# A change to a kernel

A Trainium2 kernel in raw Bass. Each change is traced through the code before it is run; then its result is given, and at the end why.

## The inputs

From the reference program:

~~~python
D_MODEL = 1024
BATCH = 1
SEQ = 1024
DEPTH = 2
DEC_BATCH = 8
DEC_SEQ = 8
PAST_LEN = 4096
PAGE_SIZE = 128
HEAD_DIM = 64
GMLP_HEADS = 8
GMLP_WIDTH = GMLP_HEADS * HEAD_DIM
CHUNK = 128
ATTN_HEADS = 8
KV_HEADS = 2
GQA_GROUP = ATTN_HEADS // KV_HEADS
ATTN_WIDTH = ATTN_HEADS * HEAD_DIM
KV_WIDTH = KV_HEADS * HEAD_DIM
WINDOW = 128
ROPE_THETA = 10000.0
MIX_WIDTH = GMLP_WIDTH + ATTN_WIDTH
IN_WIDTH = 2 * GMLP_WIDTH + ATTN_WIDTH + 2 * KV_WIDTH
D_FF = 2816
CONV_WIDTH = 3
LN_EPS = 1e-5
DEEPNORM_ALPHA = (2.0 * DEPTH) ** 0.25
DEEPNORM_BETA = (8.0 * DEPTH) ** -0.25
NEG_INF = -1e30
kernel_name = "hybrid_gmlp_swa_sink_convffn_deepnorm_step"
_drawn_inputs = setup_inputs
def setup_inputs(seed: int = 0) -> dict:
    key = jax.random.key(seed)
    ks = jax.random.split(key, 24)
    def nrm(k, shape, scale):
        return jax.random.normal(k, shape, jnp.float32) * scale
    return {
        "x_prompt": nrm(ks[0], (BATCH, SEQ, D_MODEL), 1.0),
        "x_sample": nrm(ks[1], (DEC_BATCH, DEC_SEQ, D_MODEL), 1.0),
        "cache_swa_k": nrm(ks[2], (DEPTH, DEC_BATCH, WINDOW, KV_HEADS, HEAD_DIM), 1.0),
        "cache_swa_v": nrm(ks[3], (DEPTH, DEC_BATCH, WINDOW, KV_HEADS, HEAD_DIM), 1.0),
        "cache_conv": nrm(ks[4], (DEPTH, DEC_BATCH, CONV_WIDTH - 1, 2 * D_FF), 1.0),
        "w_in": nrm(ks[5], (DEPTH, D_MODEL, IN_WIDTH), D_MODEL ** -0.5),
        "gmlp_ln_g": 1.0 + nrm(ks[6], (DEPTH, GMLP_HEADS, HEAD_DIM), 0.02),
        "gmlp_ln_b": nrm(ks[7], (DEPTH, GMLP_HEADS, HEAD_DIM), 0.02),
        "w_spatial": nrm(ks[8], (DEPTH, GMLP_HEADS, CHUNK, CHUNK), 0.5 * CHUNK ** -0.5),
        "b_spatial": 1.0 + nrm(ks[9], (DEPTH, GMLP_HEADS, CHUNK), 0.02),
        "attn_sinks": nrm(ks[10], (DEPTH, ATTN_HEADS), 0.5),
        "w_out": nrm(ks[11], (DEPTH, MIX_WIDTH, D_MODEL), MIX_WIDTH ** -0.5 * DEEPNORM_BETA),
        "ln1_g": 1.0 + nrm(ks[12], (DEPTH, D_MODEL), 0.02),
        "ln1_b": nrm(ks[13], (DEPTH, D_MODEL), 0.02),
        "w_up": nrm(ks[14], (DEPTH, D_MODEL, 2 * D_FF), D_MODEL ** -0.5),
        "conv_w": nrm(ks[15], (DEPTH, CONV_WIDTH, 2 * D_FF), CONV_WIDTH ** -0.5),
        "conv_b": nrm(ks[16], (DEPTH, 2 * D_FF), 0.02),
        "w_down": nrm(ks[17], (DEPTH, D_FF, D_MODEL), D_FF ** -0.5 * DEEPNORM_BETA),
        "ln2_g": 1.0 + nrm(ks[18], (DEPTH, D_MODEL), 0.02),
        "ln2_b": nrm(ks[19], (DEPTH, D_MODEL), 0.02),
    }
def setup_inputs(seed=0):
    import zlib
    import numpy as np
    out = dict(_drawn_inputs(seed))
    spreads = {}
    factors = {'gmlp_ln_g': 2.733,
     'gmlp_ln_b': 2.867,
     'b_spatial': 8.0,
     'attn_sinks': 8.0,
     'conv_b': 6.132}
    for name, (base, spread) in spreads.items():
        noise = np.random.default_rng([zlib.crc32(name.encode()), seed]).standard_normal(out[name].shape)
        drawn = base * np.exp(spread * noise) if base else spread * noise
        out[name] = __import__('jax').numpy.asarray(drawn.astype(out[name].dtype))
    for name, factor in factors.items():
        out[name] = (out[name] * factor).astype(out[name].dtype)
    return out
~~~

## The kernel

This version passes the check below. Parts that the changes do not touch are left out, as marked.

~~~python
from contextlib import ExitStack
import numpy as np
import concourse.bass as bass
from concourse import mybir
F32 = mybir.dt.float32
F32R = mybir.dt.float32r
ACT = mybir.ActivationFunctionType
ALU = mybir.AluOpType
AX = mybir.AxisListType
P = 128
D, SEQ, DEPTH, DB, DS = 1024, 1024, 2, 8, 8
HD, HEADS, KV, WINDOW, PAST = 64, 8, 2, 128, 4096
DFF = 2816
NS = DB * DS
T = SEQ + NS
KD = D // P
NB = SEQ // P
CH = [(0, 384), (384, 768), (768, T)]
CW = max(b - a for a, b in CH)
INT = 14
NZ = 10
OUTT = 3 * KD
# ... lines 23 to 26 left out
IN0, OUT0, UP0 = 0, INT, INT + OUTT
# ... lines 28 to 35 left out
SCALE = HD ** -0.5
NEG = -1e30
XS = 4
GM_V = 10
ZC = [2, 1, 2, 1, 2, 1, 1, 0]
ZAT = [2 + sum(ZC[:b]) for b in range(NB + 1)]
# ... lines 42 to 58 left out
        at = 1 if b == 0 else GM_V * (b - 1) + 5
    elif step == GM_V:
        at = GM_V * (b + 1) + (0 if last else 1)
    elif step <= 4 or last:
        at = GM_V * b + step
    else:
        at = GM_V * b + step + 1
    return n0 * GM_V + at
LAST_DOWN = [6, 7, 2, 3, 4, 5]
YBANK = [0, 6, 2, 4]
def out_bank(c, t):
# ... lines 70 to 76 stand in the diff
        base = 16512
        cursor = [base]
        def at(name, shape, off, dt=F32):
            return nc.alloc_sbuf_tensor_at(name, shape, dt, offset=off)
# ... lines 81 to 85 left out
        def new(name, shape, dt=F32):
            off = cursor[0]
            cursor[0] += size(shape)
            return at(name, shape, off, dt)
        xh = new("xh", [P, KD, T], F32R)
        xl = new("xl", [P, KD, T], F32R)
        h_off = cursor[0]
        hT = new("hT", [P, INT, T])
        wraw = [new(f"wraw{i}", [P, KD, 2 * P]) for i in range(2)]
        wh = [new(f"wh{i}", [P, KD, P], F32R) for i in range(2)]
        wl = [new(f"wl{i}", [P, KD, P], F32R) for i in range(2)]
        par = new("par", [P, UPT, 20])
        lnp = new("lnp", [P, 4 * KD])
# ... lines 99 to 105 stand in the diff
        sink8 = new("sink8", [P, 1])
        sinkb = new("sinkb", [P, HEADS])
        nsink = new("nsink", [P, HEADS])
        sinkp = new("sinkp", [P, 1])
        nsinkp = new("nsinkp", [P, 1])
        gst = new("gst", [P, 3, HEADS])
        ast = new("ast", [P, 6, HEADS])
        sst = new("sst", [P, 6, 4])
        epsT = new("epsT", [P, 1])
        f_off = cursor[0]
# ... lines 116 to 125 left out
        cosT = at("cosT", [P, T], a_off)
        sinT = at("sinT", [P, T], a_off + 4352)
# ... lines 128 to 133 left out
        swk = at("swk", [P, T], a_off + 8704)
        rows = at("rows", [32, UPT * P], f_off + 14336)
# ... lines 136 to 142 stand in the diff
        kraw = at("kraw", [P, DB, P], f_off)
        kcT = at("kcT", [P, DB, P + DS], f_off + 4096)
        vc = at("vc", [P, DB, P], f_off + 8448)
        Ss = at("Ss", [P, 4, P + DS], f_off + 12544)
        pTs = at("pTs", [P, 4, P], f_off + 14720)
        pTn = at("pTn", [DS, 4, P], f_off + 16768)
# ... lines 149 to 170 left out
        ps = ctx.enter_context(nc.psum_tensor("ps", [P, 8, 512], F32))
        def sem(name):
            return ctx.enter_context(nc.semaphore(name))
        S = {}
        def s(name):
            if name not in S:
                S[name] = sem(name)
            return S[name]
# ... lines 179 to 185 stand in the diff
            s(n)
        def isreg(v):
            return not isinstance(v, int)
        def turn(eng):
            eng.sem_inc(S["turn"], 1)
        def layers(eng, body):
# ... lines 192 to 197 stand in the diff
            if not isreg(j) and j < 2:
                sp.wait_ge(S["w_lo"], BEFORE + l * WT_ALL - 2 * (1 - j))
                turn(sp)
            else:
                sp.wait_ge(S["w_lo"], BEFORE + l * WT_ALL + 2 * j - 2)
                turn(sp)
        def raw_sem(j):
# ... lines 205 to 211 stand in the diff
            nc.sync.sem_inc(S[n], LN_BEFORE)
# ... lines 213 to 219 stand in the diff
                    .then_inc(raw_sem(0), 16)
            for b in range(NB + 1):
                if b >= XS:
                    sp.wait_ge(S["x_tr"], b - XS + 1)
                src = x_prompt[0, b * P:(b + 1) * P, :] if b < NB else x_sample.rearrange("b t d -> (b t) d")
                if b == XS:
                    first_pair(0)
                sp.dma_start(xin[b % XS][0:(P if b < NB else NS), :], src).then_inc(S[f"x_landed{b % XS}"], 16)
            def body(l):
                def out_pair(l, c, m):
                    j = INT // 2 + 4 * c + m
                    load_pair(sp, l, j)
                    dst, sm, cs = wraw[j % 2], raw_sem(j), slice(256 * m, 256 * m + 256)
                    sp.dma_start(dst[:, 0:4, :], w_out[l, 0:512, cs].rearrange("(k p) n -> p k n", p=P)).then_inc(sm, 16)
# ... lines 234 to 236 left out
                def pair_in(j):
                    load_pair(sp, l, j)
                    c = cols_in(j)
                    dst, sm = wraw[j % 2], raw_sem(j)
                    if c is not None:
                        sp.dma_start(dst[:], w_in[l, :, c:c + 256].rearrange("(k p) n -> p k n", p=P)).then_inc(sm, 16)
# ... lines 243 to 251 left out
                sp.wait_ge(S["dn_ev"], BEFORE + l * GR * DN)
# ... lines 253 to 264 left out
                for half in range(2):
                    src = b_spatial[l].rearrange("(j r) t -> r j t", r=2)[half]
                    sp.dma_start(bT[64 * half:64 * half + 64, :, :], src.partition_broadcast(64)).then_inc(pl, 16)
# ... lines 268 to 331 left out
                for cache, o in ((cache_k, o_ks), (cache_v, o_vs)):
                    sp.dma_start(o[l, :, 0:WINDOW - DS].rearrange("b s k d -> b s (k d)"),
                                 cache[l, :, DS:WINDOW].rearrange("b s k d -> b s (k d)")).then_inc(S["c_out"], 16)
# ... lines 335 to 347 left out
                def conv_rows(i):
                    sp.wait_ge(S["rows_ev"], (l * GR + i + 1) * 2)
                    turn(sp)
                    for n in range(2):
                        c0 = DFF * n + 256 * i
                        src = rowst[:, 2 * n:2 * n + 2, :].rearrange("r j p -> r (j p)")
                        sp.dma_start(o_cp[l, 0, :, rs(c0, 256)], src[0:2]).then_inc(S["rows_out"], 16)
                        sp.dma_start(o_cs[l, :, :, rs(c0, 256)].rearrange("b r f -> (b r) f"), src[2:18]).then_inc(S["rows_out"], 16)
# ... lines 356 to 371 left out
            for b in range(NB + 1):
                w = P if b < NB else NS
                sp.wait_ge(S[f"y_ev{b % 2}"], b // 2 + 1)
                dst = y_prompt[0, b * P:(b + 1) * P, :] if b < NB else y_sample.rearrange("b t d -> (b t) d")
                sp.dma_start(dst, ytok[b % 4][0:w, :]).then_inc(S[f"y_out{b % 4}"], 16)
# ... lines 377 to 379 left out
            sp.wait_ge(S["kv_out"], BEFORE + 32 * DEPTH)
            sp.wait_ge(S["c_out"], 32 * DEPTH)
            sp.wait_ge(S["s_out"], 256 * DEPTH)
            sp.wait_ge(S["rows_out"], BEFORE + 64 * GR * DEPTH)
        @block.gpsimd
# ... lines 385 to 390 stand in the diff
                pool.tensor_tensor(wl[slot % 2][:], wraw[par_][:, :, 128 * (slot % 2):128 * (slot % 2) + 128],
                                   wh[slot % 2][:].bitcast(F32), ALU.subtract).then_inc(S["w_lo"], 1)
            def ln_gain(l, w, c):
                a, b = CH[c]
                pool.wait_ge(S["ln_dve"], LN_BEFORE + dve_ln(l, w, c, 5))
                turn(pool)
# ... lines 397 to 403 left out
            def body(l):
                for j in range(2, 4):
                    lo(l, j, j % 4)
                pool.wait_ge(S["dn_ev"], BEFORE + l * GR * DN)
                pool.wait_ge(S["par_tr"], l + 1)
                turn(pool)
                pool.memset(BD[:], 0.0).then_inc(S["bd_zero"], 1)
                lo(l, 4, 0)
                pool.wait_ge(S["wt_ev"], l + 1)
                pool.wait_ge(S["bd_zero"], l + 1)
# ... lines 414 to 420 stand in the diff
                ln_gain(l, 0, 2)
                lo(l, UP0 + 2, (UP0 + 2) % 4)
                lo(l, UP0 + 3, (UP0 + 3) % 4)
                with pool.Fori(0, GR - 1) as i:
                    wd_lo(l, i, 0)
                    wd_lo(l, i, 1)
                    for sl in range(4):
                        lo(l, UP0 + 4 * (i + 1) + sl, (UP0 + sl) % 4)
# ... lines 429 to 438 left out
        def _(act):
# ... lines 440 to 447 left out
            def hi(l, j, slot, landed):
                act.wait_ge(S[f"w_landed{slot // 2}"], landed)
                act.wait_ge(S["gemm_done"], BEFORE + l * GD + filled(j - 1))
                act.activation(wh[slot % 2][:], wraw[slot // 2][:, :, 128 * (slot % 2):128 * (slot % 2) + 128],
                               ACT.Copy).then_inc(S["w_hi"], 1)
# ... lines 453 to 491 left out
            def m_hi(l, c):
                a, b = CH[c]
                if c == 0:
                    act.wait_ge(S["a_oev"], BEFORE + l * NB + 3)
                    act.wait_ge(S["gated"], (l + 1) * 2)
                if c == 1:
                    act.wait_ge(S["a_oev"], BEFORE + (l + 1) * NB)
                    act.wait_ge(S["s_act"], (l + 1) * 2)
                    act.wait_ge(S["s_pe"], (l + 1) * 5)
                    act.wait_ge(S["s_out"], 256 * (l + 1))
                    act.wait_ge(S["kv_out"], BEFORE + 32 * (l + 1))
                if c == 2:
                    act.wait_ge(S["gemm_done"], BEFORE + l * GD + 3 * INT + KD)
                act.activation(mh[c % 2][:, :, 0:b - a], mix[:, :, a:b], ACT.Copy).then_inc(S["m_hi"], 1)
            def body(l):
                def evac_in(p, c):
# ... lines 508 to 510 left out
                    act.wait_ge(S["gemm_done"], BEFORE + (l * GD + (2 * c + p + 1 if p < 2 else 3 * p + c + 1)))
                    e = act.activation(hT[:, t, a:b], ps[:, 3 * (p % 2) + c, 0:b - a], ACT.Gelu if t < 4 else ACT.Copy)
                    if c == 2:
                        e.then_inc(S["in_ev"], 1)
# ... lines 515 to 519 left out
                for b in range(NB + 1):
                    w = P if b < NB else NS
                    n = l * (NB + 1) + b
                    act.wait_ge(S["g_dve"], BEFORE + gm_at(l * (NB + 1), b, 4))
                    act.activation(sq[0:w, :], cb[0:w, :], ACT.Square).then_inc(S["g_act"], 1)
                    act.wait_ge(S["g_dve"], BEFORE + gm_at(l * (NB + 1), b, 5))
# ... lines 526 to 529 left out
                def zu_evac(u):
                    z, (a, b) = u // 3, CH[u % 3]
                    act.wait_ge(S["gemm_done"], BEFORE + l * GD + 3 * 10 + u + 1)
                    e = act.activation(hT[:, T_ZU + z, a:b], ps[:, u % 2, 0:b - a], ACT.Copy).then_inc(S["zu_ev"], 1)
# ... lines 534 to 540 left out
                zu_evac(1)
                act.wait_ge(S["gv_out"], 16 * (l + 1))
                def o_evac(b):
# ... lines 544 to 549 stand in the diff
                        if hf and b:
# ... lines 551 to 569 stand in the diff
                o_evac(NB - 1)
                for c in range(3):
                    for t in range(KD):
                        hi_static(l, OUT0 + KD * c + t + 2)
                        if c == 0 and t == 3:
                            act.wait_ge(S["s_dve"], l * 16 + 11)
                            for g in range(4):
                                act.activation(Ss[:, g, :], Ss[:, g, :], ACT.Exp, bias=sst[:, 1, g:g + 1], accum_out=sst[:, 3, g:g + 1])
                            act.activation(sst[:, 4, :], sst[:, 2, :], ACT.Exp).then_inc(S["s_act"], 1)
                        if c == 0 and t == 5:
                            act.wait_ge(S["s_pe"], l * 5 + 5)
                            act.activation(hT[:, T_Q:T_Q + 4, SEQ:T], ps[:, 6, 0:4 * NS].rearrange("p (j q) -> p j q", q=NS), ACT.Copy)\
                                .then_inc(S["s_act"], 1)
# ... lines 583 to 598 left out
                def up_evac(i, sl):
# ... lines 600 to 603 left out
                    for c, (a, b) in enumerate(CH):
                        early = not isreg(i) and i == 0 and sl < 2
                        act.wait_ge(S["gemm_done"], BEFORE + (gd0 + 2 * c + sl + 1 if early else gd0 + 12 * i + 3 * sl + c + 1))
# ... lines 607 to 614 left out
                def wd_hi(i, f):
                    act.wait_ge(S["wd_landed"], 16 * (l * FT + 2 * i + f + 1))
                    act.wait_ge(S["dn_pe"], BEFORE + (l * GR + i) * DN)
                    act.activation(wdh[:, f, :], wdraw[:], ACT.Copy).then_inc(S["wd_hi"], 1)
# ... lines 619 to 622 left out
                def tail_evac(c):
# ... lines 624 to 627 left out
                    act.wait_ge(S["gemm_done"], BEFORE + l * GD + GD - 2 + c)
# ... lines 629 to 635 left out
                def tail_hi(c):
# ... lines 637 to 641 left out
                    act.activation(ah[:, 1, a:b], hg[1][:, a:b], ACT.Copy).then_inc(S["tail_hi" if c < 2 else "act_hi"], 1)
# ... lines 643 to 673 left out
            for b in range(NB + 1):
                w = P if b < NB else NS
                bk = 2 * (b % 2)
                act.wait_ge(S["x_tr"], b + 1)
                src = ps[:, bk:bk + 2, :].rearrange("p b (k t) -> p (b k) t", t=P)[:, :, 0:w]
# ... lines 679 to 685 stand in the diff
                    act.wait_ge(S[f"y_out{b % 4}"], 16 * (b // 4))
                act.wait_ge(S["y_tr"], b + 1)
                bk = YBANK[b % 4]
                act.activation(ytok[b % 4][:].rearrange("p (b q) -> p b q", q=512), ps[:, bk:bk + 2, :], ACT.Copy).then_inc(S["y_ev1"], 1)
        @block.vector
        def _(dve):
            for b in range(NB + 1):
# ... lines 693 to 695 left out
                src = ps[:, bk:bk + 2, :].rearrange("p b (k t) -> p (b k) t", t=P)[:, :, 0:w]
                dve.tensor_tensor(xl[:, :, b * P:b * P + w], src, xh[:, :, b * P:b * P + w].bitcast(F32), ALU.subtract)\
                    .then_inc(S["x_lo"], 1)
            def ln(l, w, c, step):
# ... lines 700 to 706 left out
                if step == 1:
                    dve.wait_ge(S["res_ev"], l * 2 * OUTT + 2 * KD * (c + 1))
                    dve.tensor_reduce(out=st, in_=r.rearrange("p k w -> p w k"), op=ALU.add, axis=AX.X).then_inc(d, 1)
# ... lines 710 to 712 left out
                elif step == 3:
                    dve.wait_ge(S["ln_act"], LN_BEFORE + act_ln(l, w, c, 1))
                    dve.tensor_reduce(out=st, in_=sqA[:, :, 0:n].rearrange("p k w -> p w k"), op=ALU.add, axis=AX.X).then_inc(d, 1)
# ... lines 716 to 718 left out
                elif step == 5:
                    dve.wait_ge(S["ln_dve"], LN_BEFORE + dve_ln(l, w, c, 4))
                    dve.tensor_tensor(r, r, wide(st), ALU.mult).then_inc(d, 1)
                elif step == 6:
                    dve.wait_ge(S["ln_act"], LN_BEFORE + act_ln(l, w, c, 4))
                    dve.tensor_tensor(xl[:, :, a:b], r, xh[:, :, a:b].bitcast(F32), ALU.subtract).then_inc(d, 1)
                elif step == 7:
# ... lines 726 to 732 stand in the diff
                dve.tensor_copy(lnp[:], ps[:, 6, 440:472])
                dve.tensor_copy(sinkp[:], ps[:, 6, 480:481])
                dve.tensor_scalar(nsinkp[:], ps[:, 6, 480:481], -1.0, None, ALU.mult)
                dve.tensor_scalar(nsink[:], sinkb[:], -1.0, None, ALU.mult).then_inc(S["par_ev"], 1)
                dve.wait_ge(S["wt_tr"], l + 1)
                dve.tensor_copy(Wt[:], ps[:, 6:8, :].rearrange("p b (h t) -> p (b h) t", t=P)).then_inc(S["wt_ev"], 1)
                dve.wait_ge(S["in_ev"], BEFORE + l * NZ + 4)
# ... lines 740 to 742 left out
                def gm(b, step):
# ... lines 744 to 748 left out
                    def after(st):
                        dve.wait_ge(S["g_dve"], BEFORE + gm_at(l * (NB + 1), b, st))
# ... lines 751 to 754 left out
                    elif step == 2:
                        dve.wait_ge(S["g_pe"], BEFORE + 2 * n + 1)
# ... lines 757 to 778 left out
                    else:
                        dve.wait_ge(S["g_pe"], BEFORE + 2 * n + 2)
# ... lines 781 to 802 left out
                dve.tensor_tensor(kT, kT, cosT[:], ALU.mult).then_inc(S["k_rot"], 1)
                dve.tensor_tensor(swk[:], swk[:], sinT[:], ALU.mult).then_inc(S["k_rot"], 1)
                dve.wait_ge(S["k_rot"], 3 * l + 2)
                dve.tensor_tensor(kT, kT, swk[:], ALU.add).then_inc(S["k_rot"], 1)
# ... lines 807 to 809 left out
                def pre(b):
# ... lines 811 to 813 left out
                    dve.wait_ge(S["pe_s"], BEFORE + 2 * n)
                    dve.tensor_copy(kring[:, p, :], hT[:, T_K, cols]).then_inc(ap_, 1)
                    dve.wait_ge(S["pe_vtr"], BEFORE + n)
                    dve.tensor_copy(vst[:], hT[:, T_V, cols]).then_inc(ap_, 1)
                    dve.tensor_tensor(qr[p][:], hT[:, T_Q:T_Q + 4, cols], cosT[:, cols].unsqueeze(1).to_broadcast([P, 4, P]), ALU.mult)\
                        .then_inc(ap_, 1)
                    dve.wait_ge(S[f"q_sw{p}"], (l * (5 - p) + b // 2 + 1) * 64)
                    dve.tensor_tensor(swq[p][:], swq[p][:], sinT[:, cols].unsqueeze(1).to_broadcast([P, 4, P]), ALU.mult).then_inc(ap_, 1)
                    dve.wait_ge(S["a_pre"], 5 * n + 4)
                    dve.tensor_tensor(qr[p][:], qr[p][:], swq[p][:], ALU.add).then_inc(ap_, 1)
# ... lines 824 to 838 stand in the diff
                def softmax_out(b, hf):
                    k, hs = 2 * (l * NB + b) + hf, slice(4 * hf, 4 * hf + 4)
                    dve.wait_ge(S["a_exp"], k + 1)
                    dve.tensor_tensor(ast[:, 5, hs], ast[:, 3, hs], ast[:, 4, hs], ALU.add).then_inc(S["a_den"], 1)
# ... lines 843 to 860 stand in the diff
                    if b < NB - 1:
                        pre(b + 1)
                    if b in (3, 7):
# ... lines 864 to 869 stand in the diff
                    a, b = CH[c]
                    dve.wait_ge(S["m_hi"], 3 * l + c + 1)
                    dve.tensor_tensor(ml[c % 2][:, :, 0:b - a], mix[:, :, a:b], mh[c % 2][:, :, 0:b - a].bitcast(F32), ALU.subtract)\
                        .then_inc(S["m_lo"], 1)
                sd = S["s_dve"]
# ... lines 875 to 877 left out
                def s_after(k):
                    dve.wait_ge(S["s_dve"], 16 * l + k)
                dve.wait_ge(S["pe_pv"], BEFORE + (l + 1) * NB)
                dve.tensor_copy(kcT[:, :, P:P + DS], hT[:, T_K, SEQ:T].rearrange("p (b t) -> p b t", t=DS)).then_inc(sd, 1)
                dve.wait_ge(S["s_pe"], 5 * l + 1)
# ... lines 883 to 892 left out
                dve.tensor_tensor(qs, qs, seqs(swq[0][:, :, 0:NS]), ALU.add).then_inc(sd, 1)
                dve.tensor_copy(kvs[:], ps[0:NS, 7, 0:2 * P]).then_inc(sd, 1)
                dve.tensor_copy(vnew[:], ps[0:DS, 2:4, :].rearrange("p b (j d) -> p (b j) d", d=P)).then_inc(sd, 1)
                def samp_keys():
                    dve.wait_ge(S["s_pe"], 5 * l + 2)
                    dve.tensor_copy(kcT[:, :, 0:P], ps[:, 4:6, :].rearrange("p b (j s) -> p (b j) s", s=P)).then_inc(sd, 1)
                def samp_in():
                    dve.wait_ge(S["s_pe"], 5 * l + 3)
                    src = ps[:, 2:4, :].rearrange("p b (g k) -> p (b g) k", k=256)[:, :, 0:P + DS]
                    dve.scalar_tensor_tensor(out=Ss[:], in0=src, scalar=SCALE, in1=smask[:].unsqueeze(1).to_broadcast([P, 4, P + DS]),
                                             op0=ALU.mult, op1=ALU.add).then_inc(sd, 1)
                    s_after(8)
                    dve.tensor_reduce(out=sst[:, 0, :], in_=Ss[:], op=ALU.max, axis=AX.X).then_inc(sd, 1)
                    s_after(9)
                    dve.scalar_tensor_tensor(out=sst[:, 1, :], in0=sst[:, 0, :], scalar=-1.0, in1=nsinkp[:].to_broadcast([P, 4]),
                                             op0=ALU.mult, op1=ALU.min).then_inc(sd, 1)
                    s_after(10)
                    dve.tensor_tensor(sst[:, 2, :], sst[:, 1, :], sinkp[:].to_broadcast([P, 4]), ALU.add).then_inc(sd, 1)
                def samp_out():
                    dve.wait_ge(S["s_act"], 2 * l + 1)
                    dve.tensor_tensor(sst[:, 5, :], sst[:, 3, :], sst[:, 4, :], ALU.add).then_inc(sd, 1)
# ... lines 914 to 916 left out
                    dve.tensor_tensor(Ss[:], Ss[:], sst[:, 5, :].unsqueeze(2).to_broadcast([P, 4, P + DS]), ALU.mult).then_inc(sd, 1)
                def samp_turned():
                    dve.wait_ge(S["s_pe"], 5 * l + 4)
# ... lines 920 to 945 left out
                def conv(i, sl):
# ... lines 947 to 949 left out
                    dst = hg[sl] if sl < 2 else hu
# ... lines 951 to 996 left out
                    dve.tensor_tensor(mix[:, t, a:b], mix[:, t, a:b], ps[:, bk, 0:b - a], ALU.add).then_inc(S["dn_ev"], 1)
# ... lines 998 to 1093 left out
            for b in range(0, NB + 1, 2):
                w = P if b < NB else NS
                if b >= 4:
                    dve.wait_ge(S[f"y_out{b % 4}"], 16 * (b // 4))
                dve.wait_ge(S["y_tr"], b + 1)
                bk = YBANK[b % 4]
# ... lines 1100 to 1106 stand in the diff
                if b >= 2:
                    pe.wait_ge(S["x_lo"], b - 1)
                for k in range(KD):
                    o = ps[:, 2 * (b % 2) + k // 4, 128 * (k % 4):128 * (k % 4) + w]
# ... lines 1111 to 1117 stand in the diff
                for (ah_, al_), (bh_, bl_) in pairs:
                    for lhs, rhs in ((ah_, bh_), (ah_, bl_), (al_, bh_)):
                        e = nc.tensor.matmul(out, lhs, rhs, start=(m == 0), stop=(m == n - 1))
# ... lines 1121 to 1126 left out
            def ln(l, w, c, step):
# ... lines 1128 to 1132 left out
                else:
                    if step == 1:
                        pe.wait_ge(S["dn_ev"], BEFORE + ((l + 1) * GR - 1) * DN + KD * (c + 1))
# ... lines 1136 to 1141 left out
            def body(l):
                def chunk(j, slot, c, bank):
                    a, b = CH[c]
                    pass3(ps[:, bank, 0:b - a], [(wtile(slot, k), xtile(k, a, b)) for k in range(KD)]).then_inc(S["gemm_done"], 1)
                def two_chunks(j, c, hi_ready, lo_ready):
                    a, b = CH[c]
                    hi_ready()
                    for u in range(2):
# ... lines 1150 to 1157 left out
                        e.then_inc(S["gemm_done"], 1)
# ... lines 1159 to 1163 left out
                def in_chunk(p, c):
                    if c == 0:
                        pe.wait_ge(S["w_lo"], BEFORE + l * WT_ALL + p + 1)
                        if p >= 2:
                            pe.wait_ge(S["in_ev"], BEFORE + l * NZ + p - 1)
# ... lines 1169 to 1186 left out
                for b in range(NB + 1):
# ... lines 1188 to 1190 left out
                    pe.wait_ge(S["g_dve"], BEFORE + gm_at(l * (NB + 1), b, 1))
# ... lines 1192 to 1194 left out
                    e.then_inc(S["g_pe"], 1)
# ... lines 1196 to 1201 left out
                    pe.wait_ge(S["g_dve"], BEFORE + gm_at(l * (NB + 1), b, 9))
# ... lines 1203 to 1208 left out
                    e.then_inc(S["g_pe"], 1)
                def zu(u):
                    if u % 3 == 0:
                        pe.wait_ge(S["w_lo"], BEFORE + l * WT_ALL + 10 + u // 3 + 1)
                    if u < 2:
                        pe.wait_ge(S["in_ev"], BEFORE + l * NZ + 9)
# ... lines 1215 to 1217 left out
                def scores(b, hf):
                    n = l * NB + b
                    pe.wait_ge(S["a_pre"], 5 * n + 5)
                    pe.wait_ge(S["a_sm"], BEFORE + 2 * n + hf)
# ... lines 1222 to 1226 left out
                    e.then_inc(S["pe_s"], 1)
                def values_in(b):
                    n = l * NB + b
                    pe.wait_ge(S["a_pre"], 5 * n + 2)
                    pe.wait_ge(S["a_vr"], BEFORE + n)
                    turn(pe)
# ... lines 1233 to 1247 stand in the diff
                        o = 64 * kv
                        for sl in range(2):
                            e = nc.tensor.matmul(ps[o:o + 64, 6, :], vring[:, sl, o:o + 64],
                                                 pTb[:, sl, 4 * kv:4 * kv + 4, :], start=(sl == 0), stop=(sl == 1))
                    e.then_inc(S["pe_pv"], 1)
# ... lines 1253 to 1269 left out
                pe.transpose(ps[:, 7, P:2 * P], kring[:, (NB - 1) % 2, :], ident[:]).then_inc(S["kv_tr"], 1)
                sp_ = S["s_pe"]
                pe.wait_ge(S["kv_ev"], l + 1)
                turn(pe)
                pe.transpose(ps[0:NS, 7, 0:P], hT[:, T_K, SEQ:T], ident[:])
                pe.transpose(ps[0:NS, 7, P:2 * P], hT[:, T_V, SEQ:T], ident[:])
                for b in range(DB):
                    e = pe.transpose(ps[0:DS, 2 + b // 4, P * (b % 4):P * (b % 4) + P], hT[:, T_V, SEQ + DS * b:SEQ + DS * b + DS], ident[:])
# ... lines 1278 to 1284 stand in the diff
                    e.then_inc(sp_, 1)
                def samp_scores():
                    pe.wait_ge(S["s_dve"], 16 * l + 7)
                    turn(pe)
# ... lines 1289 to 1295 left out
                def samp_turned():
                    pe.wait_ge(S["s_dve"], 16 * l + 14)
# ... lines 1298 to 1302 left out
                def samp_values():
                    pe.wait_ge(S["s_dve"], 16 * l + 16)
                    pe.wait_ge(S["a_oev"], BEFORE + (l + 1) * NB)
# ... lines 1306 to 1315 left out
                for c, (a, b) in enumerate(CH):
                    for t in range(KD):
# ... lines 1318 to 1332 left out
                        e.then_inc(S["gemm_done"], 1)
# ... lines 1334 to 1350 left out
                def down(i, norm=False):
# ... lines 1352 to 1354 left out
                    for c, (a, b) in enumerate(CH):
# ... lines 1356 to 1359 left out
                        for t in range(KD):
# ... lines 1361 to 1368 left out
                            e.then_inc(S["dn_pe"], 1)
                            if norm and c == 2 and t == 0:
                                ln(l, 1, 0, 1)
                for c in range(2):
                    pe.wait_ge(S["ln_dve"], LN_BEFORE + dve_ln(l, 0, c, 6))
                    for sl in range(2):
                        pe.wait_ge(S["w_lo"], BEFORE + l * WT_ALL + UP0 + sl + 1)
                        pe.wait_ge(S["res_ev"], l * 2 * OUTT + 2 * (18 + 3 * sl + c) + 2)
# ... lines 1377 to 1380 left out
                two_chunks(UP0, 2, lambda: pe.wait_ge(S["ln_act"], LN_BEFORE + act_ln(l, 0, 2, 4)), lambda: pe.wait_ge(S["ln_dve"], LN_BEFORE + dve_ln(l, 0, 2, 6)))
# ... lines 1382 to 1411 left out
def constants():
    half = HD // 2
    inv = (np.float32(10000.0) ** (-np.arange(half, dtype=np.float32) / np.float32(half))).astype(np.float32)
    pos = np.concatenate([np.arange(SEQ), np.tile(PAST + np.arange(DS), DB)]).astype(np.float32)
    ang = (pos[None, :] * inv[:, None]).astype(np.float32)
    cos, sin = np.cos(ang), np.sin(ang)
# ... lines 1418 to 1435 stand in the diff
         (DEPTH, DB, WINDOW, KV, HD), (DEPTH, DB, WINDOW, KV, HD), (DEPTH, DB, 2, 2 * DFF), (DEPTH, DB, DS, HEADS, HD)]
def kernel(**inputs):
# ... lines 1438 to 1453 left out
~~~

## The check

Each version is built for the chip and then run in the instruction-level simulator with its race detector on. The run must end, and the outputs must be finite and agree with the reference within bounds. A version can fail by a data race, a semaphore race, a deadlock, NaN or inf, wrong values, a read of memory that it has not written, or a refusal by the build. The simulator fills memory that was never written with NaN and refuses most reads of bytes that still belong to an earlier tile.

## Change 1, to the kernel above

~~~diff
--- before.py
+++ after.py
@@ -70,7 +70,7 @@
     return (KD * c + t) % 6 if c else t % 2
 def trunk(nc, x_prompt, x_sample, cache_k, cache_v, cache_conv, w_in, gmlp_g, gmlp_b, w_spatial,
           b_spatial, sinks, w_out, ln1_g, ln1_b, w_up, conv_w, conv_b, w_down, ln2_g, ln2_b,
-          c_cos, c_sin, c_mask, c_smask, c_ident, c_sel,
+          c_cos, c_sin, c_band, c_bandT, c_smask, c_ident, c_sel,
           y_prompt, y_sample, o_kp, o_vp, o_cp, o_ks, o_vs, o_cs, o_gv):
     ctx = ExitStack()
     with ctx:
@@ -99,7 +99,9 @@
         lnraw = new("lnraw", [P, P])
         ident = new("ident", [P, P])
         ones = new("ones", [P, P])
-        mask = new("mask", [P, 3, 2 * P])
+        band = new("band", [P, P])
+        bandT = new("bandT", [P, P])
+        negs = new("negs", [P, P])
         smask = new("smask", [P, P + DS])
         selS = new("selS", [P, P])
         stat = [new("stat0", [P, CW]), at("stat1", [P, CW], h_off + 24576)]
@@ -136,7 +138,7 @@
         assert f_off + 14336 + 22528 <= end
         xin = [at(f"xin{i}", [P, D], f_off + 4096 * i) for i in range(XS)]
         wsraw = at("wsraw", [P, HEADS, P], h_off + 13 * 4352 + 0)
-        Sb = at("Sb", [P, HEADS, 2 * P], f_off)
+        Sb = at("Sb", [P, 2, HEADS, P], f_off)
         pTb = at("pTb", [P, 2, HEADS, P], f_off + 8192)
         kvs = at("kvs", [NS, 2 * P], a_off + 12800)
         ktok = at("ktok", [P, P], a_off + 8704)
@@ -179,7 +181,7 @@
         for n in ("const_landed x_landed0 x_landed1 x_landed2 x_landed3 x_tr x_hi x_lo par_landed cs_landed bd_landed bd_zero par_tr "
                   "par_ev wt_tr wt_ev wt_ok w_landed0 w_landed1 w_hi w_lo gemm_done in_ev zu_ev zu_gelu gated up_ev res_ev "
                   "g_dve g_pe g_act gv_out k_sw k_rot q_sw0 q_sw1 a_pre a_sm a_max a_m a_neg a_vr a_exp a_den a_rd a_nrm "
-                  "a_ptev a_oev pe_vtr pe_s pe_tr pe_pv kv_tr kv_ev kv_out kvc_landed s_pe s_dve s_act s_out c_out "
+                  "a_ptc a_ptm a_pts a_cur a_oev pe_vtr pe_s pe_tr pe_pv kv_tr kv_ev kv_out kvc_landed s_pe s_dve s_act s_out c_out "
                   "m_hi m_lo ln_dve ln_act ln_pe ln_pool resid wd_landed wd_hi wd_lo conv gelu prod act_hi act_lo "
                   "tail_ev tail_cv tail_prod tail_hi tail_lo "
                   "rows_pe rows_ev rows_out dn_pe dn_ev y_tr y_ev0 y_ev1 y_out0 y_out1 y_out2 y_out3 turn pad_ok tick").split():
@@ -192,6 +194,8 @@
             with eng.Fori(0, DEPTH) as l:
                 body(l)
         rs = bass.ds
+        def heads_of(x, hf):
+            return x.rearrange("p (k f j) q -> p k f j q", k=2, f=2)[:, :, hf]
         BEFORE, LN_BEFORE = 1, 6
         n_par = 15
         def load_pair(sp, l, j):
@@ -205,7 +209,7 @@
             return S[f"w_landed{j % 2}"]
         def cols_in(pair):
             return [512, 768, 1536, None, None, 0, 256][pair]
-        for n in ("a_oev a_ptev a_sm a_vr dn_ev dn_pe g_dve g_pe gemm_done in_ev kv_out pe_pv pe_s pe_tr "
+        for n in ("a_oev a_ptc a_ptm a_sm a_vr dn_ev dn_pe g_dve g_pe gemm_done in_ev kv_out pe_pv pe_s pe_tr "
                   "pe_vtr resid rows_out rows_pe up_ev w_lo wd_lo").split():
             nc.sync.sem_inc(S[n], BEFORE)
         for n in ("ln_dve", "ln_act"):
@@ -213,7 +217,7 @@
         block = ctx.enter_context(nc.Block())
         @block.sync
         def _(sp):
-            for dst, src in ((ident[:], c_ident), (mask[:], c_mask), (smask[:], c_smask), (selS[0:HEADS, :], c_sel)):
+            for dst, src in ((ident[:], c_ident), (band[:], c_band), (bandT[:], c_bandT), (smask[:], c_smask), (selS[0:HEADS, :], c_sel)):
                 sp.dma_start(dst, src).then_inc(S["const_landed"], 16)
             def first_pair(l):
                 sp.dma_start(wraw[0][:], w_in[l, :, cols_in(0):cols_in(0) + 256].rearrange("(k p) n -> p k n", p=P))\
@@ -385,6 +389,7 @@
         def _(pool):
             pool.memset(ones[:], 1.0 / D).then_inc(S["pad_ok"], 1)
             pool.memset(epsT[:], EPS).then_inc(S["pad_ok"], 1)
+            pool.memset(negs[:], NEG).then_inc(S["pad_ok"], 1)
             def lo(l, j, slot):
                 pool.wait_ge(S["w_hi"], l * WT_ALL + j + 1)
                 par_ = slot // 2
@@ -414,7 +419,19 @@
                 turn(pool)
                 pool.affine_select(out=Wt[:], in_=Wt[:], compare_op=ALU.is_ge, fill=0.0, base=0,
                                    pattern=[[0, HEADS], [1, P]], channel_multiplier=-1).then_inc(S["wt_ok"], 1)
-                for j in range(5, UP0):
+                for j in range(5, INT):
+                    lo(l, j, j % 4)
+                def kept(b, hf):
+                    k = 2 * (l * NB + b) + hf
+                    pool.wait_ge(S["a_ptc"], BEFORE + k + 1)
+                    turn(pool)
+                    keep = heads_of(pTb[:, b % 2], hf)
+                    pool.affine_select(out=keep, in_=keep, compare_op=ALU.is_ge, fill=0.0, base=0,
+                                       pattern=[[0, 2], [0, 2], [1, P]], channel_multiplier=-1).then_inc(S["a_pts"], 1)
+                for b in range(NB):
+                    kept(b, 0)
+                    kept(b, 1)
+                for j in range(INT, UP0):
                     lo(l, j, j % 4)
                 lo(l, UP0, UP0 % 4)
                 lo(l, UP0 + 1, (UP0 + 1) % 4)
@@ -544,6 +561,14 @@
                     act.wait_ge(S["pe_pv"], BEFORE + l * NB + b + 1)
                     act.activation(hT[:, T_Q:T_Q + 4, b * P:b * P + P], ps[:, 6, :].rearrange("p (j q) -> p j q", q=P), ACT.Copy)\
                         .then_inc(S["a_oev"], 1)
+                def current(b, hf):
+                    k = 2 * (l * NB + b) + hf
+                    act.wait_ge(S["pe_s"], BEFORE + k + 1)
+                    act.wait_ge(S["pe_tr"], BEFORE + (k - 3 if b >= 2 else 2 * l * NB))
+                    src = ps[:, 2:4, :].rearrange("p b (h s k) -> p (b h) s k", s=2, k=P)[:, :, b % 2, :]
+                    act.activation(Sb[:, b % 2, 4 * hf:4 * hf + 4, :], src, ACT.Copy).then_inc(S["a_cur"], 1)
+                current(0, 0)
+                current(0, 1)
                 for b in range(NB):
                     n = l * NB + b
                     for hf in range(2):
@@ -551,19 +576,20 @@
                             o_evac(b - 1)
                         act.wait_ge(S["a_neg"], 2 * n + hf + 1)
                         for h in range(4 * hf, 4 * hf + 4):
-                            act.activation(Sb[:, h, :], Sb[:, h, :], ACT.Exp, bias=ast[:, 1, h:h + 1],
+                            act.activation(Sb[:, b % 2, h, :], Sb[:, b % 2, h, :], ACT.Exp, bias=ast[:, 1, h:h + 1], scale=SCALE,
                                            accum_out=ast[:, 3, h:h + 1])
                         act.activation(ast[:, 4, 4 * hf:4 * hf + 4], ast[:, 2, 4 * hf:4 * hf + 4], ACT.Exp).then_inc(S["a_exp"], 1)
                     for u in range(ZAT[b], ZAT[b + 1]):
                         zu_evac(u)
                     act.wait_ge(S["pe_pv"], BEFORE + n)
+                    if b < NB - 1:
+                        current(b + 1, 0)
                     for hf in range(2):
-                        for sl in range(2):
-                            k = 4 * n + 2 * hf + sl
-                            act.wait_ge(S["pe_tr"], BEFORE + k + 1)
-                            src = ps[:, 4 + sl, :].rearrange("p (k c) -> p k c", k=2)
-                            dst = pTb[:, sl, :, :].rearrange("p (k f j) q -> p k f (j q)", k=2, f=2)[:, :, hf, :]
-                            act.activation(dst, src, ACT.Copy).then_inc(S["a_ptev"], 1)
+                        act.wait_ge(S["pe_tr"], BEFORE + 2 * n + hf + 1)
+                        src = ps[:, 4 + hf, :].rearrange("p (k j q) -> p k j q", k=2, j=2)
+                        act.activation(heads_of(pTb[:, b % 2], hf), src, ACT.Copy).then_inc(S["a_ptc"], 1)
+                    if b < NB - 1:
+                        current(b + 1, 1)
                     if b in (2, 6):
                         zu_gelu(b // 4)
                 m_hi(l, 0)
@@ -679,7 +705,7 @@
                 act.activation(xh[:, :, b * P:b * P + w], src, ACT.Copy).then_inc(S["x_hi"], 1)
                 if b >= NB - 2 and b < NB:
                     hi_static(0, b - NB + 2)
-            act.wait_ge(S["pad_ok"], 2)
+            act.wait_ge(S["pad_ok"], 3)
             layers(act, body)
             for b in range(1, NB, 2):
                 if b >= 4:
@@ -726,7 +752,7 @@
                     dve.wait_ge(S["ln_act"], LN_BEFORE + act_ln(l, w, c, 4))
                     dve.tensor_scalar(r, r, ALPHA, None, ALU.mult).then_inc(S["resid"], 1)
             def body(l):
-                dve.wait_ge(S["const_landed"], 64)
+                dve.wait_ge(S["const_landed"], 80)
                 dve.wait_ge(S["par_tr"], l + 1)
                 for bk in range(2):
                     dve.tensor_copy(par[:, 22 * bk:22 * bk + 22, :], ps[:, 6 + bk, 0:440].rearrange("p (f r) -> p f r", r=20))
@@ -824,15 +850,18 @@
                 def softmax_in(b, hf):
                     n, hs = l * NB + b, slice(4 * hf, 4 * hf + 4)
                     k = 2 * n + hf
-                    dve.wait_ge(S["pe_s"], BEFORE + k + 1)
-                    dve.wait_ge(S["pe_tr"], BEFORE + (2 * k - 2 if b else 4 * n))
-                    dve.scalar_tensor_tensor(out=Sb[:, hs, :], in0=ps[:, 2:4, :].rearrange("p b (h k) -> p (b h) k", k=2 * P),
-                                             scalar=SCALE, in1=mask[:, b % 2 if b else 2, :].unsqueeze(1).to_broadcast([P, 4, 2 * P]),
-                                             op0=ALU.mult, op1=ALU.add).then_inc(S["a_sm"], 1)
+                    dve.wait_ge(S["a_cur"], k + 1)
+                    turn(dve)
+                    if b:
+                        prev = ps[:, 2:4, :].rearrange("p b (h s k) -> p (b h) s k", s=2, k=P)[:, :, 1 - b % 2, :]
+                    else:
+                        prev = negs[:].unsqueeze(1).to_broadcast([P, 4, P])
+                    dve.copy_predicated(Sb[:, b % 2, hs, :], band[:].bitcast(mybir.dt.uint32).unsqueeze(1).to_broadcast([P, 4, P]), prev)\
+                        .then_inc(S["a_sm"], 1)
                     dve.wait_ge(S["a_sm"], BEFORE + k + 1)
-                    dve.tensor_reduce(out=ast[:, 0, hs], in_=Sb[:, hs, :], op=ALU.max, axis=AX.X).then_inc(S["a_max"], 1)
+                    dve.tensor_reduce(out=ast[:, 0, hs], in_=Sb[:, b % 2, hs, :], op=ALU.max, axis=AX.X).then_inc(S["a_max"], 1)
                     dve.wait_ge(S["a_max"], k + 1)
-                    dve.scalar_tensor_tensor(out=ast[:, 1, hs], in0=ast[:, 0, hs], scalar=-1.0, in1=nsink[:, hs],
+                    dve.scalar_tensor_tensor(out=ast[:, 1, hs], in0=ast[:, 0, hs], scalar=-SCALE, in1=nsink[:, hs],
                                              op0=ALU.mult, op1=ALU.min).then_inc(S["a_m"], 1)
                     dve.wait_ge(S["a_m"], k + 1)
                     dve.tensor_tensor(ast[:, 2, hs], ast[:, 1, hs], sinkb[:, hs], ALU.add).then_inc(S["a_neg"], 1)
@@ -843,18 +872,25 @@
                     dve.wait_ge(S["a_den"], k + 1)
                     dve.reciprocal(ast[:, 5, hs], ast[:, 5, hs]).then_inc(S["a_rd"], 1)
                     dve.wait_ge(S["a_rd"], k + 1)
-                    dve.tensor_tensor(Sb[:, hs, :], Sb[:, hs, :], ast[:, 5, hs].unsqueeze(2).to_broadcast([P, 4, 2 * P]), ALU.mult)\
+                    dve.tensor_tensor(Sb[:, b % 2, hs, :], Sb[:, b % 2, hs, :], ast[:, 5, hs].unsqueeze(2).to_broadcast([P, 4, P]), ALU.mult)\
                         .then_inc(S["a_nrm"], 1)
+                def previous(b, hf):
+                    k = 2 * (l * NB + b) + hf
+                    dve.wait_ge(S["pe_tr"], BEFORE + k + 1)
+                    src = ps[:, 4 + hf, :].rearrange("p (k j q) -> p k j q", k=2, j=2)
+                    dve.tensor_tensor(heads_of(pTb[:, 1 - b % 2], hf), src,
+                                      bandT[:].unsqueeze(1).unsqueeze(1).to_broadcast([P, 2, 2, P]), ALU.mult).then_inc(S["a_ptm"], 1)
                 def gate(pair):
                     dve.wait_ge(S["zu_gelu"], 2 * l + pair + 1)
                     dve.wait_ge(S["g_dve"], BEFORE + (l + 1) * (NB + 1) * GM_V)
                     zu = hT[:, T_ZU + 2 * pair:T_ZU + 2 * pair + 2, :]
                     dve.tensor_tensor(zu, zu, hT[:, T_ZV + 2 * pair:T_ZV + 2 * pair + 2, :], ALU.mult).then_inc(S["gated"], 1)
                 pre(0)
+                dve.wait_ge(S["pad_ok"], 3)
+                softmax_in(0, 0)
+                softmax_in(0, 1)
                 for b in range(NB):
                     n = l * NB + b
-                    softmax_in(b, 0)
-                    softmax_in(b, 1)
                     dve.wait_ge(S["pe_vtr"], BEFORE + n + 1)
                     dve.wait_ge(S["pe_pv"], BEFORE + n)
                     dve.tensor_copy(vring[:, b % 2, :], ps[:, 7, 0:P]).then_inc(S["a_vr"], 1)
@@ -864,6 +900,10 @@
                         gate(b // 4)
                     softmax_out(b, 0)
                     softmax_out(b, 1)
+                    for hf in range(2):
+                        previous(b, hf)
+                        if b < NB - 1:
+                            softmax_in(b + 1, hf)
                 dve.wait_ge(S["kv_tr"], l + 1)
                 dve.tensor_copy(ktok[:], ps[:, 7, P:2 * P]).then_inc(S["kv_ev"], 1)
                 def m_lo(c):
@@ -1100,7 +1140,7 @@
                 dve.tensor_copy(ytok[b % 4][0:w, :].rearrange("p (b q) -> p b q", q=512), ps[0:w, bk:bk + 2, :]).then_inc(S["y_ev0"], 1)
         @block.tensor
         def _(pe):
-            pe.wait_ge(S["const_landed"], 64)
+            pe.wait_ge(S["const_landed"], 80)
             for b in range(NB + 1):
                 w = P if b < NB else NS
                 pe.wait_ge(S[f"x_landed{b % XS}"], 16 * (b // XS + 1))
@@ -1111,7 +1151,7 @@
                     e = pe.transpose(o, xin[b % XS][0:w, 128 * k:128 * k + 128], ident[0:w, 0:w])
                 e.then_inc(S["x_tr"], 1)
             pe.wait_ge(S["x_lo"], NB + 1)
-            pe.wait_ge(S["pad_ok"], 2)
+            pe.wait_ge(S["pad_ok"], 3)
             def pass3(out, pairs):
                 n = 3 * len(pairs)
                 m = 0
@@ -1233,15 +1273,16 @@
                     pe.transpose(ps[:, 7, 0:P], vst[:], ident[:]).then_inc(S["pe_vtr"], 1)
                 def turned(b, hf):
                     pe.wait_ge(S["a_nrm"], 2 * (l * NB + b) + hf + 1)
-                    for sl in range(2):
-                        k = 4 * (l * NB + b) + 2 * hf + sl
-                        pe.wait_ge(S["a_ptev"], BEFORE + (k - 1 if b or hf else 4 * l * NB))
-                        for i in range(4):
-                            e = pe.transpose(ps[:, 4 + sl, P * i:P * i + P], Sb[:, 4 * hf + i, P * sl:P * sl + P], ident[:])
-                        e.then_inc(S["pe_tr"], 1)
+                    k = 2 * (l * NB + b) + hf
+                    for n in ("a_ptc", "a_ptm"):
+                        pe.wait_ge(S[n], BEFORE + (k - 1 if b else 2 * l * NB))
+                    for i in range(4):
+                        e = pe.transpose(ps[:, 4 + hf, P * i:P * i + P], Sb[:, b % 2, 4 * hf + i, :], ident[:])
+                    e.then_inc(S["pe_tr"], 1)
                 def values(b):
                     n = l * NB + b
-                    pe.wait_ge(S["a_ptev"], BEFORE + 4 * n + 4)
+                    pe.wait_ge(S["a_ptm"], BEFORE + 2 * n + 2)
+                    pe.wait_ge(S["a_pts"], 2 * n + 2)
                     pe.wait_ge(S["a_vr"], BEFORE + n + 1)
                     pe.wait_ge(S["a_oev"], BEFORE + n)
                     for kv in range(KV):
@@ -1278,7 +1319,8 @@
                 e.then_inc(sp_, 1)
                 def samp_keys():
                     pe.wait_ge(S["kvc_landed"], 32 * (l + 1))
-                    pe.wait_ge(S["a_ptev"], BEFORE + (l + 1) * 4 * NB)
+                    pe.wait_ge(S["a_ptc"], BEFORE + (l + 1) * 2 * NB)
+                    pe.wait_ge(S["a_ptm"], BEFORE + (l + 1) * 2 * NB)
                     turn(pe)
                     for b in range(DB):
                         e = pe.transpose(ps[:, 4 + b // 4, P * (b % 4):P * (b % 4) + P], kraw[:, b, :], ident[:])
@@ -1418,18 +1460,14 @@
     cosT = np.concatenate([cos] * 4, axis=0).astype(np.float32)
     sinT = np.concatenate([-sin, sin] * 2, axis=0).astype(np.float32)
     q, k = np.arange(P)[:, None], np.arange(P)[None, :]
-    prev = np.where(k > q, 0.0, NEG)
-    cur = np.where(k <= q, 0.0, NEG)
-    none = np.full((P, P), NEG)
-    mask = np.stack([np.concatenate([cur, prev], 1), np.concatenate([prev, cur], 1), np.concatenate([cur, none], 1)],
-                    axis=1).astype(np.float32)
+    band = (k > q).astype(np.float32)
     t = np.arange(P)[:, None] % DS
     smask = np.concatenate([np.where(k > t, 0.0, NEG), np.where(np.arange(DS)[None, :] <= t, 0.0, NEG)], axis=1).astype(np.float32)
     ident = np.eye(P, dtype=np.float32)
     row = np.arange(P)
     head = 4 * ((row // 32) % 2) + (row % 32) // 8
     sel = (head[None, :] == np.arange(HEADS)[:, None]).astype(np.float32)
-    return dict(c_cos=cosT, c_sin=sinT, c_mask=mask, c_smask=smask, c_ident=ident, c_sel=sel)
+    return dict(c_cos=cosT, c_sin=sinT, c_band=band, c_bandT=np.ascontiguousarray(band.T), c_smask=smask, c_ident=ident, c_sel=sel)
 _INS = ["x_prompt", "x_sample", "cache_swa_k", "cache_swa_v", "cache_conv", "w_in", "gmlp_ln_g", "gmlp_ln_b", "w_spatial",
         "b_spatial", "attn_sinks", "w_out", "ln1_g", "ln1_b", "w_up", "conv_w", "conv_b", "w_down", "ln2_g", "ln2_b"]
 _OUTS = [(1, SEQ, D), (DB, DS, D), (DEPTH, 1, WINDOW, KV, HD), (DEPTH, 1, WINDOW, KV, HD), (DEPTH, 1, 2, 2 * DFF),
~~~

### Trace

1. The diff, hunk by hunk.
- Arguments: `c_mask` becomes `c_band`, `c_bandT`.
- SBUF: `mask` (3072 bytes per partition) is replaced by `band`, `bandT`, `negs` (1536 bytes).
- `Sb` becomes `[P, 2, HEADS, P]`, two slots at `f_off`, still 8192 bytes.
- Semaphores: `a_ptev` is replaced by `a_ptc`, `a_ptm`, `a_pts`, `a_cur`. `a_ptc` and `a_ptm` start at BEFORE = 1.
- `heads_of` is added. Five constant loads replace four, and `const_landed` waits rise to 80.
- Pool: `negs` memset, `pad_ok` 3; `kept(b, hf)` for all blocks goes between `lo` 13 and `lo` 14.
- ACT: `current` copies scores from banks 2 and 3 to `Sb`. Exp gains `scale=SCALE`. The transposed copies read bank 4+hf.
- DVE: `copy_predicated` merges the previous block's scores; `previous` writes the other slot of `pTb`.
- PE: `turned` makes four transposes per half. `values` waits on `a_ptm` and `a_pts`, `samp_keys` on `a_ptc` and `a_ptm`.
- Host constants follow.

2. Does one 128-wide row hold the right keys? Current keys satisfy k <= q and previous keys k > q, so each column serves exactly one block. `band` is k > q and selects the previous score; 1.0 bitcast to uint32 is nonzero. At b = 0 the selected value is -1e30 from `negs`, whose exponential is 0. The maximum is unscaled, `scalar=-SCALE` scales it before the minimum with `nsink`, and Exp applies the same scale. The arithmetic holds.

3. Transposed side: partition is k, column is q. `affine_select` computes q - k and keeps k <= q in slot b%2. `bandT` keeps k > q in slot 1-b%2. `vring[:, b % 2, :]` holds the current values, so slots match. Head 4hf+2k+j goes to index 4k+2hf+j, as the removed copy placed it. The sums agree.

4. Constants: 5 loads * 16 = 80, matched on PE and DVE. Pool makes three `pad_ok` increments; DVE waits 3 before `negs` is read. SBUF shrinks by 1536 bytes. Nothing is left open here.

5. Reuse of `Sb`: `current(b, hf)` waits `pe_tr` at BEFORE + k - 3 for b >= 2. The slot's last reader is `turned(b-2, hf)`, index k-4, whose increment makes the count BEFORE + k - 3. For l = 0, b = 2, hf = 0: k = 4, wait 2, met by the first `turned`. At b = 7, hf = 1: k = 15, wait 13, index 11. For b < 2 the wait is BEFORE + 2*l*NB, all earlier layers. Ordered.

6. Banks 2 and 3: `scores(b, 1)` waits `a_sm` at BEFORE + 2n + 1. The increment follows `copy_predicated`, which waits `a_cur` at k+1. PE therefore overwrites only after ACT and DVE have both read, and those two reads are ordered. `copy_predicated` has at most two SBUF tensor inputs, all starting at partition 0.

7. Reuse of `pTb`: ACT waits `pe_pv` at BEFORE + n before its copies. DVE waits the same count before the `vring` copy, ahead of `previous`. `values(b-1)` itself waited for `a_pts`, so Pool's writes are also done. Ordered.

8. Banks 4 and 5: `turned` waits both `a_ptc` and `a_ptm` at BEFORE + k - 1, the count after index k-2, so writes follow both reads. What orders the two readers? ACT waits `pe_tr` at BEFORE + 2n + hf + 1 and reads `ps[:, 4 + hf, :]`. DVE's `previous` waits the same count and reads the same bank. Neither waits for the other. The Trainium skill's PSUM page counts ACT and DVE reads of one bank and quadrant at once as a collision. This is a possible bank conflict; whether the detector reports two reads is not shown.

9. Does DVE's new wait stall PE? `previous(b, hf)` needs `pe_tr` index 2n+hf before `softmax_in(b+1, hf)`. The removed wait, `2 * k - 2` with four increments per block, gave 4n+2 at (b+1, 0) and 4n+4 at (b+1, 1). Those are the same `turned` halves, so this adds no cycle. ACT's `current(b+1, 0)` now needs `scores(b+1, 0)` before `a_ptc` of block b. The PE order that decides this is left out.

10. Pool's place in the chain, l = 0. `values(0)` waits `a_pts` at 2, from `kept(0, 0)` and `kept(0, 1)`. Pool's queue is in order, and these stand behind `for j in range(5, INT): lo(l, j, j % 4)`, so behind `lo(0, 13, 1)`. That `lo` starts with `pool.wait_ge(S["w_hi"], l * WT_ALL + j + 1)`, the value 14. When does ACT make its 14th `w_hi`? `hi(l, 13, ...)` writes `wh[1]`, whose previous tenant is tile 11, and `hi` waits `gemm_done`. Tile 11 is z = 1, chunks u = 3, 4, 5 by `z, (a, b) = u // 3, CH[u % 3]`. So wh[1] is free only after `zu(5)`.

11. Where are those chunks? ZAT = [2, 4, 5, 7, 8, 10, 11, 12, 12]. ACT evacuates u = 2, 3 in block 0, u = 4 in block 1, u = 5, 6 in block 2. The printed block loop has no other conversion call, and the body of `zu_evac` after its copy is left out. After attention the first conversion is `hi_static(l, OUT0 + KD * c + t + 2)`, tile 16. Tiles 12 to 15 must therefore be converted earlier, one per zu tile of three chunks: the two-tile lead puts tile 13 at the end of tile 11, u = 5, in block 2.

12. Is block 2 reachable? In block 1 at hf = 1, ACT calls `o_evac(0)`, which waits `pe_pv` at BEFORE + 1, from `values(0)`. The chain is: ACT waits `values(0)`; PE waits `a_pts` 2; Pool waits `w_hi` 14; ACT gives it only in block 2. DVE is also stuck, since its block 1 waits `pe_pv` at BEFORE + 1. Before the change Pool had no part in `values`, so its wait at `lo` 13 was harmless.

13. Could tile 13 be converted before `o_evac(0)`? It would need `zu(5)` finished in block 0, while bank 1 is free only after `zu_evac(3)` there, and the printed `zu_evac(4)` comes in block 1. PE would have to run two chunks ahead of the ACT distribution. PE's interleaving and the exact `hi` call are left out, so this is strongly indicated and not certain.

14. Remaining waits: `samp_keys` uses BEFORE + (l+1)*16 on both semaphores, matching 16 increments per layer. `turned`'s local `n` only names a semaphore and is not reused as a number.

15. Weighing: the masking algebra and buffer reuse hold. The ACT/DVE reads of one bank are a possible conflict. The leading fault is the cycle through Pool's in-order queue, on every schedule if tile 13 is converted with u = 5. The forecast is that the run stalls in the first layer's attention with Pool waiting for `w_hi` 14.

Verdict before the run: it deadlocks (chance of passing: 20 in 100).

### Result

The version failed with a data race.

~~~text
PsumBankConflict: PSUM bank conflict (core 0): Activation READ(ps) and the earlier DVE READ(ps) both use PSUM bank 4, partitions 0-31, and nothing orders them: the earlier instruction is DVE instruction #140 and engine Activation is only synchronized with DVE instructions through #136.
Prior Instruction I-3301 : DVE TensorTensor wait:S[pe_tr]>=R[DVE_tmp_3241] out=[dt.float32@pTb_104_set+1024:[[2048, 128], [512, 2], [1, 256]]] in=[dt.float32@ps_set+2048:[[4096, 128], [1, 512]], dt.float32@bandT_64_set:[[128, 128], [0, 2], [0, 2], [1, 128]]] op=AluOpType.mult  update:S[a_ptm]++1
Current Instruction I-1674 : ACT Activation wait:S[pe_tr]>=R[Activation_tmp_1620] out=[dt.float32@pTb_104_set:[[2048, 128], [512, 2], [1, 256]]] in=[dt.float32@ps_set+2048:[[4096, 128], [1, 512]], 0, 1, 0] func=ActivationFunctionType.Copy  update:S[a_ptc]++1
~~~

## Trying a fix

Step 8 found it: DVE I-3301 is `previous`, Activation I-1674 the copy that increments `a_ptc`; both wait only on `pe_tr` and read bank 4. An `a_ptm` wait on ACT supplies the missing order, and DVE gains no dependence on ACT's later work.

~~~diff
--- before.py
+++ after.py
@@ -587,4 +587,5 @@
                     for hf in range(2):
                         act.wait_ge(S["pe_tr"], BEFORE + 2 * n + hf + 1)
+                        act.wait_ge(S["a_ptm"], BEFORE + 2 * n + hf + 1)
                         src = ps[:, 4 + hf, :].rearrange("p (k j q) -> p k j q", k=2, j=2)
                         act.activation(heads_of(pTb[:, b % 2], hf), src, ACT.Copy).then_inc(S["a_ptc"], 1)
~~~

Count BEFORE + 2n + hf + 1 is reached only after the same half's `previous`, so both banks are read in turn. The one `softmax_in` between the two halves needs `current(b + 1, 0)`, which ACT issued earlier, so the wait closes no cycle. The main risk is the stall of steps 10 to 13: Pool's `kept` stands behind `lo` 13. The race came early enough to have hidden it. Chance of passing: 50 in 100.

The patched version deadlocked.

~~~text
DeadlockException: Deadlock detected!
simulate(): machine quiescent with 17 timeline(s) still parked — deadlock:
  Core 0: PE waits for PL, PL waits for ACT, ACT waits for PE.
  The program has branches, so an instruction said to be still to come may never run.
  Core 0: PE is stuck at I-6462 (EventSemaphore, just before kernel.py:1292): a_pts (Sem148) is 0 and must be >= 2. PL I-998 (TensorScalarAffineSelect, kernel.py:429) would add 1, but comes 3 instructions after I-989, where PL is stuck; 15 more instructions would add to it.
  Core 0: PL is stuck at I-989 (TensorTensor, kernel.py:396): w_hi (Sem119) is 13 and must be >= 14. ACT I-1379
~~~

### A second try, on top of the first

The first try's cause was right and its fault is gone; the deadlock that it hid now shows, as steps 10 to 13 foretold. PE in `values(0)` has `a_pts` 0 and needs 2. PL (Pool) would add from `kept`, but is stuck in `lo(l, 13, 1)`, needing `w_hi` 14 with 13 made. The ACT line is cut; that conversion likely follows chunk u = 5, in ACT's block 2, behind `o_evac(0)` and `o_evac(1)`. The change set it off by ordering `range(5, INT)` before every `kept`. A repair must put `kept` of blocks 0 and 1 before `lo` 13, and `lo` 13 before zu tile 13's first chunk, u = 9, evacuated in block 4. Just before `kept(2, 0)` meets both and keeps `w_lo` in order.

~~~diff
--- before.py
+++ after.py
@@ -420,5 +420,5 @@
                 pool.affine_select(out=Wt[:], in_=Wt[:], compare_op=ALU.is_ge, fill=0.0, base=0,
                                    pattern=[[0, HEADS], [1, P]], channel_multiplier=-1).then_inc(S["wt_ok"], 1)
-                for j in range(5, INT):
+                for j in range(5, INT - 1):
                     lo(l, j, j % 4)
                 def kept(b, hf):
@@ -430,4 +430,6 @@
                                        pattern=[[0, 2], [0, 2], [1, P]], channel_multiplier=-1).then_inc(S["a_pts"], 1)
                 for b in range(NB):
+                    if b == 2:
+                        lo(l, INT - 1, (INT - 1) % 4)
                     kept(b, 0)
                     kept(b, 1)
~~~

`values(0)` and `values(1)` no longer depend on tile 13, so ACT can reach u = 5 in block 2 and make `w_hi` 14 before its copies there. Every `lo` still runs once and in order. Two risks rest on left-out lines: where SP's weight loads that count `w_lo` stand among the query loads, since `lo` 14 and 15 still follow all `kept`, and a later race that the stall hid. Chance of passing: 68 in 100.

The patched version passed the check.

The passing run confirms both cures together. The Pool hunk was not tested alone, and the patched version was not run on a chip. The tile-13 conversion point was a guess at left-out lines. "A repair must" holds only while the selects and `lo` 13 stay on Pool and the zu chunks keep their blocks: another engine could make the selects, for example. Besides ordering the two reads of each bank, the ACT wait puts the first half's copy behind `softmax_out(b, 1)` and, in every block but the last, the second half's copy behind `softmax_in(b + 1, 0)`.

## Why change 1 failed

The Trainium skill's PSUM page decides the first fault: two engines in one bank and quadrant at once collide, reads against reads included. On a chip that would mean error 1004 and mostly wrong data for the readers, whenever the reads overlap. Before the change only ACT read the transposed scores from banks 4 and 5 in the attention blocks; DVE's read of these banks in `samp_keys`, of transposed cache keys, comes after those blocks.

The second fault follows from a queue that runs in order: an increment behind a blocked wait cannot be made, even if its own inputs are ready. Before the change `values` waited for nothing from Pool, so `lo` 13 could stand blocked until ACT had converted its tile.

The trace in hindsight. Step 8 found the exact pair and then lowered it to "a possible bank conflict; whether the detector reports two reads is not shown". The page it cited includes read against read, so the missing order deserved to be weighed as a failure. The detector looks for missing order, so two waits met by the same `pe_tr` increment were enough, whatever the timing.

Step 15 then repeated "possible conflict", called the cycle the leading fault and did not use the order of events. Step 12 puts ACT's stall at `o_evac(0)` in block 1, whereas the unordered reads of bank 4 are already there in block 0. Even with the cycle real, the race is met first.

The cycle of steps 10 to 13 was real, as the run with the reads ordered showed. The verdict named the second of two faults. Steps 10 and 12 decide it, and they hold. The position of u = 5 in block 2, from `ZAT`, recounts correctly; that tile 13 is converted there still rests on left-out lines.

To carry over. When a change lets a second engine access a PSUM bank, check that in each quadrant both touch one access is ordered after the other, directly or through further waits, reads against reads included. Two waits on the same producer give no such order. With two faults in hand, place both in the run's order and forecast the one met first.
